# A change to a kernel

A Trainium2 kernel in Tile for eight cores. Each change is traced through the code before it is run; then its result is given, and at the end why.

## The inputs

From the reference program:

~~~python
D_MODEL = 2048
BATCH = 1
SEQ = 512
DEPTH = 1
CHUNK = 64
Q_BLOCK = 128
SB_HEADS = 8
SB_HEAD_DIM = 128
SB_WIDTH = SB_HEADS * SB_HEAD_DIM
SA_HEADS = 8
SA_HEAD_DIM = 128
SA_WIDTH = SA_HEADS * SA_HEAD_DIM
IDX_HEADS = 16
IDX_DIM = 64
TOPK_MAX = 256
RMS_EPS = 1e-6
IN_WIDTH = 4 * SB_WIDTH + 4 * SA_WIDTH + IDX_HEADS * IDX_DIM + IDX_DIM + IDX_HEADS + 2 * D_MODEL
kernel_name = "hybrid_stickbreak_dsa_gated_block"
_drawn_inputs = setup_float32
def setup_float32(seed: int = 0) -> dict:
    key = jax.random.key(0)
    ks = jax.random.split(key, 7)
    x = jax.random.normal(ks[0], (BATCH, SEQ, D_MODEL), jnp.float32)
    norm_gain = 1.0 + 0.01 * jax.random.normal(ks[1], (DEPTH, D_MODEL), jnp.float32)
    w_in = jax.random.normal(ks[2], (DEPTH, D_MODEL, IN_WIDTH), jnp.float32) * D_MODEL ** -0.5
    w_branch_sb = jax.random.normal(ks[3], (DEPTH, SB_WIDTH, D_MODEL), jnp.float32) * SB_WIDTH ** -0.5
    w_branch_sa = jax.random.normal(ks[4], (DEPTH, SA_WIDTH, D_MODEL), jnp.float32) * SA_WIDTH ** -0.5
    w_out = jax.random.normal(ks[5], (DEPTH, D_MODEL, D_MODEL), jnp.float32) * D_MODEL ** -0.5
    final_norm_gain = 1.0 + 0.01 * jax.random.normal(ks[6], (D_MODEL,), jnp.float32)
    return {"x": x, "norm_gain": norm_gain, "w_in": w_in, "w_branch_sb": w_branch_sb,
            "w_branch_sa": w_branch_sa, "w_out": w_out, "final_norm_gain": final_norm_gain}
def setup_float32(seed=0):
    import zlib
    import numpy as np
    out = dict(_drawn_inputs(seed))
    spreads = {}
    factors = {'norm_gain': 3.462, 'final_norm_gain': 5.574}
    for name, (base, spread) in spreads.items():
        noise = np.random.default_rng([zlib.crc32(name.encode()), seed]).standard_normal(out[name].shape)
        drawn = base * np.exp(spread * noise) if base else spread * noise
        out[name] = __import__('jax').numpy.asarray(drawn.astype(out[name].dtype))
    for name, factor in factors.items():
        out[name] = (out[name] * factor).astype(out[name].dtype)
    return out
def setup_inputs():
    return {k: jnp.asarray(v).astype(jnp.bfloat16) for k, v in setup_float32(0).items()}
~~~

## The kernel

This version passes the check below.

~~~python
import numpy as np
import concourse.bass as bass
from concourse import mybir
from concourse.libnrt import PhysicalAddress, get_dma_mask_from_physical
from concourse.masks import make_identity
from concourse.replica_groups import logical_to_physical_core_id
BF = mybir.dt.bfloat16
F32 = mybir.dt.float32
ACT = mybir.ActivationFunctionType
ALU = mybir.AluOpType
AX = mybir.AxisListType
GROUPS = [list(range(8))]
NEG = -1.0e30
GONE = -3.0e38
GONE_T = -2.0e38
def input_shard_spec():
    cols = ("core_a", "core_b", "hbm")
    return {
        "x": (None, cols, None),
        "w_branch_sb": (None, None, cols),
        "w_branch_sa": (None, None, cols),
        "w_out": (None, None, cols),
        "final_norm_gain": (cols,),
    }
def kernel(tc, ins, outs):
    nc = tc.nc
    x, w_in, out = ins["x"][0], ins["w_in"][0], outs[0][0]
    P, S, D, KT = 128, 512, 2048, 16
    wv_all = w_in.rearrange("(k p) c -> p k c", p=P)
    pid_s = nc.sync.partition_id()
    slopes = np.exp2(-(np.arange(8, dtype=np.float32) + 1.0))
    cst_np = np.zeros((8, P, 4), np.float32)
    cst_np[:, :, 0] = slopes[:, None]
    cst_np[:, :, 1] = (64.0 * (np.arange(8) + 1.0))[:, None]
    cst_d = nc.inline_tensor(cst_np, name="percore")
    with tc.sbuf_pool(name="const", bufs=1) as cp, tc.sbuf_pool(name="act", bufs=1) as ap, \
            tc.sbuf_pool(name="wts", bufs=4) as wp, tc.sbuf_pool(name="tmp", bufs=2) as tp, \
            tc.psum_pool(name="mm", bufs=3) as mmp, tc.psum_pool(name="tps", bufs=2) as tpp, \
            tc.psum_pool(name="at", bufs=2) as atp, tc.psum_pool(name="acc", bufs=1) as accp:
        G_SB, G_SA = 9296, 11344
        xown = tp.tile([64, D], BF, name="xown", bufs=1)
        nc.sync.dma_start(out=xown[:], in_=x[:, :])
        gnat = cp.tile([KT, P], BF, name="gnat")
        nc.sync.dma_start(out=gnat[:], in_=ins["norm_gain"][0].rearrange("(k p) -> k p", p=P))
        w_kw = cp.tile([P, KT, 80], BF, name="w_kw")
        nc.sync.dma_start(out=w_kw[:], in_=wv_all[:, :, 9216:9296])
        def load_w(col0, stride=P, after=None):
            t = wp.tile([P, KT, P], BF, tag="w", name="w_in")
            if after is not None:
                nc.gpsimd.tensor_copy(out=t[0:1, 0, 0:1], in_=after)
            nc.sync.dma_start(out=t[:], in_=wv_all[:, :, bass.ds(pid_s * stride + col0, P)])
            return t
        w_qi = wp.tile([P, KT, P], BF, tag="w", name="w_qi")
        def load_qi(k0, k1):
            nc.sync.dma_start(out=w_qi[:, k0:k1, :], in_=wv_all[:, k0:k1, bass.ds(pid_s * P + 8192, P)])
        cst = cp.tile([P, 16], F32, name="cst")
        nc.sync.dma_start(out=cst[:, 0:4], in_=cst_d[bass.ds(pid_s, 1), :, :].rearrange("o p f -> (o p) f"))
        load_qi(0, 4)
        ident = cp.tile([P, P], BF, name="ident")
        make_identity(nc, ident[:])
        ET = mybir.EngineType
        order = tc.manual_schedule(engines={ET.PE, ET.Activation, ET.DVE})
        order.__enter__()
        early = tc.manual_schedule(engines={ET.Pool, ET.SP})
        early.__enter__()
        warm = atp.tile([P, S], F32, tag="at", name="warm")
        def warmup(n):
            for _ in range(n):
                nc.tensor.matmul(warm[:, 0:P], lhsT=ident[:], rhs=ident[:], start=True, stop=True)
        warmup(10)
        xo = cp.tile([P, KT, 64], BF, name="xo")
        xops = [tpp.tile([P, 8, P], BF, tag="tps", name="xops") for _ in range(2)]
        def x_transposes(k0, k1):
            for k in range(k0, k1):
                nc.tensor.transpose(xops[k // 8][:, k % 8, 0:64], xown[:, k * P:(k + 1) * P], ident[0:64, 0:64])
        x_transposes(0, 8)
        nc.vector.tensor_copy(out=xo[:, 0:4, :], in_=xops[0][:, 0:4, 0:64])
        nc.scalar.copy(out=w_qi[0:1, 4, 0:1], in_=xops[0][0:1, 7, 0:1])
        load_qi(4, 8)
        gps = accp.tile([P, 8, P], BF, tag="acc", name="gps")
        nc.tensor.transpose(gps[:, 0, 0:KT], gnat[:], ident[0:KT, 0:KT])
        gT = cp.tile([P, KT], F32, name="gT")
        nc.vector.tensor_copy(out=gT[:], in_=gps[:, 0, 0:KT])
        x_transposes(8, 16)
        xgf = cp.tile([P, KT, 64], F32, tag="t_w_branch_sb", name="xgf")
        xg2 = cp.tile([P, 2, KT, 64], BF, name="xg2")
        for g in range(2):
            ks = slice(8 * g, 8 * g + 8)
            nc.vector.tensor_tensor(out=xgf[:, ks], in0=xops[g][:, :, 0:64],
                                    in1=gT[:, ks].unsqueeze(2).to_broadcast([P, 8, 64]), op=ALU.mult)
            nc.scalar.copy(out=xg2[:, 0, ks], in_=xgf[:, ks])
            if g == 0:
                nc.scalar.copy(out=xo[:, 4:8, :], in_=xops[0][:, 4:8, 0:64])
                nc.scalar.copy(out=w_qi[0:1, 8, 0:1], in_=xo[0:1, 4, 0:1])
                load_qi(8, 16)
        wq2 = cp.tile([P, 2, KT, P], BF, tag="big_e", name="wq2")
        def fold_wq(c):
            for j in range(5):
                k = 4 * c + j
                if j < 4:
                    nc.vector.tensor_scalar(out=wq2[:, 0, k, :], in0=w_qi[:, k, :], scalar1=gT[:, k:k + 1],
                                            scalar2=None, op0=ALU.mult)
                if j > 0:
                    nc.vector.scalar_tensor_tensor(out=wq2[:, 1, k - 1, :], in0=w_qi[:, k - 1, :],
                                                   scalar=gT[:, k - 1:k], in1=wq2[:, 0, k - 1, :], op0=ALU.mult,
                                                   op1=ALU.subtract)
        fold_wq(0)
        nc.vector.tensor_copy(out=xo[:, 8:16, :], in_=xops[1][:, :, 0:64])
        xR = cp.tile([P, 4, 8, 4, 64], BF, tag="big_d", name="xR")
        xov = xo[:].rearrange("p (c k) f -> p c (k f)", c=4)
        with tc.collective(replica_groups=GROUPS, shared_outs=[xR[:]], sems=4, stream="x") as cc:
            def send_x(c):
                return cc.remote_dma_broadcast_einops(xR[:, c].rearrange("p r k f -> p r (k f)"), xov[:, c],
                                                      remote_sem=cc.sems[c], repeat="R p f -> S p R f")
            inc = [send_x(0), send_x(1)]
            identf = cp.tile([P, P], F32, name="identf")
            make_identity(nc, identf[:])
            onesf = cp.tile([P, P], F32, name="onesf")
            nc.gpsimd.memset(onesf[:], 1.0)
            epst = cp.tile([P, 16], F32, name="epst")
            nc.gpsimd.memset(epst[:], -0.5)
            dist = cp.tile([P, S], F32, name="dist")
            nc.gpsimd.iota(dist[:], pattern=[[-1, S]], base=384, channel_multiplier=1,
                           allow_small_or_imprecise_dtypes=True)
            kio = cp.tile([64, S], F32, name="kio")
            nc.gpsimd.iota(kio[:], pattern=[[1, S]], base=0, channel_multiplier=0, allow_small_or_imprecise_dtypes=True)
            nv = cp.tile([64, S], F32, name="nv")
            nc.gpsimd.tensor_scalar(out=nv[:], in0=kio[:], scalar1=cst[0:64, 1:2], scalar2=None, op0=ALU.is_ge)
            inc += [send_x(2), send_x(3)]
            nc.gpsimd.tensor_tensor(out=xg2[:, 1], in0=xgf[:], in1=xg2[:, 0], op=ALU.subtract)
            for c in range(4):
                cc.wait_inc(cc.sems[c], inc[c], acquire=[xR[:, c]])
        def xr(k):
            return xR[:, k // 4, :, k % 4, :]
        xT = cp.tile([P, KT, S], BF, tag="big_b", name="xT")
        def gain_x(k, eng):
            dst = xT[:, k, :].rearrange("p (r f) -> p r f", r=8)
            if eng == "v":
                nc.vector.tensor_scalar(out=dst, in0=xr(k), scalar1=gT[:, k:k + 1], scalar2=None, op0=ALU.mult)
            else:
                nc.scalar.activation(out=dst, in_=xr(k), func=ACT.Copy, scale=gT[:, k:k + 1])
        ssq_t = cp.tile([64, 16], F32, name="ssq")
        ssq = ssq_t[:, 0:1]
        sq = cp.tile([64, D], BF, tag="t_w_branch_sa", name="sq")
        nc.scalar.activation(out=sq[:], in_=xown[:], func=ACT.Square, accum_out=ssq)
        ms_t = cp.tile([64, 16], F32, name="ms")
        ms = ms_t[:, 0:1]
        rso_t = cp.tile([64, 16], F32, name="rso")
        rso = rso_t[:, 0:1]
        dg = cp.tile([64, 64], F32, name="dg")
        fold_wq(1)
        nc.vector.tensor_scalar(out=ms, in0=ssq, scalar1=1.0 / D, scalar2=1e-6, op0=ALU.mult, op1=ALU.add)
        nc.gpsimd.tensor_tensor(out=rso, in0=ms, in1=epst[0:64, 0:1], op=ALU.pow)
        kst = ap.tile([P, 8, 2, 64], BF, name="kst")
        nc.gpsimd.memset(kst[64:128, :, 1, :], 0.0)
        w_ksb = wp.tile([P, KT, P], BF, tag="w", name="w_in")
        nc.vector.tensor_copy(out=w_ksb[0:1, 0, 0:1], in_=wq2[0:1, 1, 7, 0:1])
        nc.sync.dma_start(out=w_ksb[:], in_=wv_all[:, :, bass.ds(pid_s * P + 1024, P)])
        fold_wq(2)
        nc.vector.tensor_scalar(out=dg[:], in0=identf[0:64, 0:64], scalar1=rso, scalar2=None, op0=ALU.mult)
        gain_x(2, "v")
        gain_x(3, "v")
        fold_wq(3)
        for c in range(4):
            gain_x(4 * c, "a")
            gain_x(4 * c + 1, "a")
        bias = cp.tile([P, S], F32, name="bias")
        nc.scalar.activation(out=bias[:], in_=dist[:], func=ACT.Abs, scale=cst[:, 0:1])
        esel = cp.tile([P, P], BF, name="esel")
        nc.gpsimd.tensor_scalar(out=esel[:], in0=ident[:], scalar1=NEG, scalar2=None, op0=ALU.mult)
        ipair = cp.tile([P, 64], F32, name="ipair")
        nc.gpsimd.tensor_tensor(out=ipair[:], in0=identf[:, 0:64], in1=identf[:, 64:128], op=ALU.add)
        mneg = cp.tile([64, S], F32, name="mneg")
        nc.gpsimd.tensor_scalar(out=mneg[:], in0=nv[:], scalar1=NEG, scalar2=None, op0=ALU.mult)
        warmup(22)
        pk = atp.tile([P, S], F32, tag="at", name="pk")
        def pk_half(l):
            for k in range(KT):
                nc.tensor.matmul(pk[0:80, 0:64], lhsT=w_kw[:, k, :], rhs=xg2[:, l, k, :],
                                 start=(l == 0 and k == 0), stop=(l == 1 and k == KT - 1))
        ps_qi = mmp.tile([P, S], F32, tag="mm", name="ps_qi")
        def qi_chunk(c):
            for k in range(4 * c, 4 * c + 4):
                for l in range(2):
                    nc.tensor.matmul(ps_qi[:], lhsT=wq2[:, l, k, :], rhs=xr(k), start=(k == 0 and l == 0),
                                     stop=(k == KT - 1 and l == 1))
        qi_chunk(0)
        qi_chunk(1)
        pk_half(0)
        qi_chunk(2)
        pk_half(1)
        rown = cp.tile([P, 64], F32, name="rown")
        rps = atp.tile([P, S], F32, tag="at", name="rps")
        nc.tensor.matmul(rps[:, 0:64], lhsT=onesf[0:64, :], rhs=dg[:], start=True, stop=True)
        nc.vector.tensor_copy(out=rown[:], in_=rps[:, 0:64])
        kf = ap.tile([64, 64], F32, name="kf")
        nc.vector.tensor_tensor(out=kf[:], in0=pk[0:64, 0:64], in1=rown[0:64, :], op=ALU.mult)
        khl = ap.tile([64, 2, 64], BF, name="khl")
        nc.vector.tensor_copy(out=khl[:, 0, :], in_=kf[:])
        nc.vector.tensor_tensor(out=khl[:, 1, :], in0=kf[:], in1=khl[:, 0, :], op=ALU.subtract)
        wT = ap.tile([P, 2, 64], F32, name="wT")
        for d in range(2):
            nc.vector.tensor_copy(out=wT[64:80, d, :], in_=pk[64:80, 0:64])
        for k in (6, 7, 10, 11, 14, 15):
            gain_x(k, "v")
        qi_chunk(3)
        qhl = ap.tile([P, 2, S], BF, name="qhl")
        nc.scalar.copy(out=qhl[:, 0, :], in_=ps_qi[:])
        nc.vector.tensor_tensor(out=qhl[:, 1, :], in0=ps_qi[:], in1=qhl[:, 0, :], op=ALU.subtract)
        rbc4 = cp.tile([P, 8, 64], F32, name="rbc4")
        rbc = rbc4[:].rearrange("p r f -> p (r f)")
        qst = ap.tile([P, 8, 2, 64], BF, name="qst")
        xresT = cp.tile([P, 2, 8, 64], BF, name="xresT")
        with tc.collective(replica_groups=GROUPS, shared_outs=[qst[:], kst[:], rbc4[:], xresT[:]], sems=4,
                           stream="idx") as cc:
            i3 = cc.remote_dma_broadcast_einops(rbc4[:], rown[:], remote_sem=cc.sems[2], repeat="R p f -> S p R f")
            i1 = cc.remote_dma_broadcast_einops(kst[64:128, :, 0, :], khl[:, 0, :], remote_sem=cc.sems[0],
                                                repeat="R p f -> S p R f")
            i1 += cc.remote_dma_broadcast_einops(kst[0:64], khl[:], remote_sem=cc.sems[0],
                                                 repeat="R p l f -> S p R l f")
            i2 = 0
            for l in range(2):
                for h in range(2):
                    i2 += cc.remote_dma_broadcast_einops(
                        qst[l * 64:(l + 1) * 64, :, h, :],
                        qhl[h * 64:(h + 1) * 64, l, :].rearrange("p (s f) -> p s f", s=8),
                        remote_sem=cc.sems[1], rearrange="R p S f -> S p R f")
            cc.wait_inc(cc.sems[0], i1, acquire=[kst[:]])
            cc.wait_inc(cc.sems[1], i2, acquire=[qst[:]])
            cc.wait_inc(cc.sems[2], i3, acquire=[rbc4[:]])
            i4 = sum(cc.remote_dma_broadcast_einops(xresT[:, j], xo[:].rearrange("p (s j) f -> p j s f", s=8)[:, j],
                                                    remote_sem=cc.sems[3], rearrange="R p S f -> S p R f")
                     for j in range(2))
            cc.wait_inc(cc.sems[3], i4, acquire=[xresT[:]])
        early.__exit__(None, None, None)
        gate_mark = qhl[0:1, 1, 0:1]
        w_qsb = load_w(0, after=gate_mark)
        w_v = cp.tile([P, KT, 2, P], BF, tag="big_c", name="w_v")
        nc.gpsimd.tensor_copy(out=w_v[0:1, 0, 0, 0:1], in_=gate_mark)
        nc.sync.dma_start(out=w_v[:, :, 0, :], in_=wv_all[:, :, bass.ds(pid_s * P + 2048, P)])
        nc.gpsimd.tensor_copy(out=w_v[0:1, 0, 1, 0:1], in_=gate_mark)
        nc.sync.dma_start(out=w_v[:, :, 1, :], in_=wv_all[:, :, bass.ds(pid_s * P + 6144, P)])
        w_zsb = load_w(3072, after=gate_mark)
        w_ksa = load_w(5120, after=gate_mark)
        w_qsa = load_w(4096)
        w_zsa = load_w(7168)
        wg = [load_w((G_SB if i < 2 else G_SA) + (i % 2) * P, stride=256) for i in range(4)]
        clock = [0.0]
        deferred = []
        def defer(us, fn):
            deferred.append((clock[0] + us, len(deferred), fn))
        def run_deferred():
            while True:
                due = sorted([d for d in deferred if d[0] <= clock[0]])
                if not due:
                    return
                deferred.remove(due[0])
                due[0][2]()
        def scaled(ps, out_ap, scale=1.0):
            raw = tp.tile([P, S], F32, tag="raw", name="raw")
            nc.scalar.activation(out=raw[:], in_=ps[:], func=ACT.Copy, scale=scale)
            nc.gpsimd.tensor_tensor(out=out_ap, in0=raw[:], in1=rbc, op=ALU.mult)
        def proj(w, name, done):
            ps = mmp.tile([P, S], F32, tag="mm", name="ps_" + name)
            for k in range(KT):
                nc.tensor.matmul(ps[:], lhsT=w[:, k, :], rhs=xT[:, k, :], start=(k == 0), stop=(k == KT - 1))
                yield 0.262
            done(ps)
        HS = 128.0 ** -0.5
        res = {}
        def qk(w, name, scale):
            t = ap.tile([P, S], BF, name=name)
            res[name] = t
            return proj(w, name, lambda ps: scaled(ps, t[:], scale))
        def zproj(w, name):
            t = ap.tile([P, S], F32, name=name)
            res[name] = t
            def done(ps):
                zt = tp.tile([P, S], F32, tag="e0", name="zt")
                scaled(ps, zt[:])
                def act():
                    th = tp.tile([P, S], F32, tag="zth", name="zth")
                    nc.scalar.activation(out=th[:], in_=zt[:], func=ACT.Tanh, scale=0.5)
                    nc.gpsimd.tensor_tensor(out=th[:], in0=th[:], in1=zt[:], op=ALU.mult)
                    nc.gpsimd.tensor_tensor(out=t[:], in0=th[:], in1=zt[:], op=ALU.add)
                defer(2.0, act)
            return proj(w, name, done)
        gts = [ap.tile([P, 2, S], F32, name="gt%d" % b) for b in range(2)]
        def gate(i):
            t = gts[i // 2][:, i % 2, :]
            def done(ps):
                nc.vector.tensor_tensor(out=t, in0=ps[:], in1=rbc, op=ALU.mult)
                defer(1.5, lambda: nc.scalar.activation(out=t, in_=t, func=ACT.Tanh, scale=0.5))
            return proj(wg[i], "g%d" % i, done)
        v = ap.tile([P, 4, 2, P], BF, name="v")
        rstd = cp.tile([P, 16], F32, name="rstd")
        def vproj():
            for tp2 in range(2):
                ps = mmp.tile([P, 2, 256], F32, tag="mm", name="ps_v")
                for tt in range(2):
                    t = tp2 * 2 + tt
                    for k in range(KT):
                        nc.tensor.matmul(ps[:, tt, :], lhsT=xT[:, k, t * P:(t + 1) * P],
                                         rhs=w_v[:, k, :, :].rearrange("p a b -> p (a b)"),
                                         start=(k == 0), stop=(k == KT - 1))
                        yield 0.131
                for tt in range(2):
                    t = tp2 * 2 + tt
                    nc.scalar.activation(out=v[:, t, :, :].rearrange("p a b -> p (a b)"), in_=ps[:, tt, :],
                                         func=ACT.Copy, scale=rstd[:, t:t + 1])
        queue = [qk(w_ksb, "k_sb", 1.0), qk(w_qsb, "q_sb", HS), vproj(), zproj(w_zsb, "z_sb"),
                 qk(w_ksa, "k_sa", 1.0), qk(w_qsa, "q_sa", HS), zproj(w_zsa, "z_sa"),
                 gate(0), gate(1), gate(2), gate(3)]
        queue_left = [len(queue)]
        def fill(us):
            end = clock[0] + us
            while clock[0] < end - 0.01:
                if not queue:
                    clock[0] = end
                    run_deferred()
                    return
                try:
                    clock[0] += next(queue[0])
                except StopIteration:
                    queue.pop(0)
                run_deferred()
        def fill_until(n):
            while len(queue) > n:
                try:
                    clock[0] += next(queue[0])
                except StopIteration:
                    queue.pop(0)
                run_deferred()
        fill(2.6)
        wtp = atp.tile([P, S], F32, tag="at", name="wtp")
        nc.tensor.transpose(wtp[:, 0:16], wT[64:80, :, :].rearrange("p a b -> p (a b)"), identf[64:80, 64:80])
        wsel = ap.tile([P, 8], F32, name="wsel")
        wtv = wtp[:, 0:16].rearrange("p (j h) -> p j h", h=2)
        nc.vector.tensor_copy(out=wsel[0:64, :], in_=wtv[0:64, :, 0])
        nc.vector.tensor_copy(out=wsel[64:128, :], in_=wtv[64:128, :, 1])
        accs = ap.tile([P, S], F32, name="accs")
        for j in range(8):
            dp = atp.tile([P, S], F32, tag="at", name="dp")
            lq = qst[:, j, :, :].rearrange("p a b -> p (a b)")
            nc.tensor.matmul(dp[:], lhsT=lq, rhs=kst[:, :, 0, :], start=True, stop=False)
            nc.tensor.matmul(dp[:], lhsT=lq, rhs=kst[:, :, 1, :], start=False, stop=True)
            rl = tp.tile([P, S], F32, tag="rl", name="rl")
            nc.scalar.activation(out=rl[:], in_=dp[:], func=ACT.Relu)
            if j == 0:
                nc.vector.tensor_scalar(out=accs[:], in0=rl[:], scalar1=wsel[:, 0:1], scalar2=None, op0=ALU.mult)
            else:
                nc.vector.scalar_tensor_tensor(out=accs[:], in0=rl[:], scalar=wsel[:, j:j + 1], in1=accs[:],
                                               op0=ALU.mult, op1=ALU.add)
            fill(0.2)
        fill(1.6)
        sps = accp.tile([64, S], F32, tag="acc", name="sps")
        nc.tensor.matmul(sps[:], lhsT=ipair[:], rhs=accs[:], start=True, stop=True)
        for t in range(4):
            rsc = tp.tile([P, P], F32, tag="rsc", name="rsc")
            nc.vector.tensor_tensor_reduce(out=rsc[:], in0=rbc[:, t * P:(t + 1) * P], in1=identf[:], scale=1.0,
                                           scalar=0.0, op0=ALU.mult, op1=ALU.add, accum_out=rstd[:, t:t + 1])
        work = ap.tile([64, S], F32, name="work")
        nc.vector.tensor_tensor(out=work[:], in0=sps[:], in1=mneg[:], op=ALU.add)
        def topk_round():
            m8 = tp.tile([64, 8], F32, tag="m8", name="m8")
            nc.vector.max(out=m8[:], in_=work[:])
            nc.vector.match_replace(out=work[:], in_to_replace=m8[:], in_values=work[:], imm_value=GONE)
        osb = accp.tile([P, S], F32, tag="acc", name="osb")
        wts = {}
        def pv_transpose(pt, t, eng):
            tps = tpp.tile([P, 4, P], BF, tag="tps", name="ptps")
            for kb in range(t + 1):
                nc.tensor.transpose(tps[:, kb, :], pt[:, kb * P:(kb + 1) * P], ident[:])
            pT = tp.tile([P, 4, P], BF, tag="pT", name="pT")
            if eng == "a":
                nc.scalar.copy(out=pT[:, 0:t + 1, :], in_=tps[:, 0:t + 1, :])
            else:
                nc.vector.tensor_copy(out=pT[:, 0:t + 1, :], in_=tps[:, 0:t + 1, :])
            return pT
        def pv(pT, t, b, ops):
            for kb in range(t + 1):
                nc.tensor.matmul(ops[:, t * P:(t + 1) * P], lhsT=v[:, kb, b, :], rhs=pT[:, kb, :], start=(kb == 0),
                                 stop=(kb == t))
        def sb_first(t):
            n = (t + 1) * P
            zp = atp.tile([P, S], F32, tag="at", name="zp")
            nc.tensor.matmul(zp[:, 0:n], lhsT=res["q_sb"][:, t * P:(t + 1) * P], rhs=res["k_sb"][:, 0:n], start=True,
                             stop=True)
            kp = tp.tile([P, S], F32, tag="kp", name="kp")
            nc.scalar.activation(out=kp[:, 0:n], in_=zp[:, 0:n], func=ACT.Sigmoid, scale=-1.0)
            sg = tp.tile([P, S], F32, tag="sg", name="sg")
            nc.scalar.activation(out=sg[:, 0:n], in_=zp[:, 0:n], func=ACT.Sigmoid)
            for m, other in ((kp, 1.0), (sg, 0.0)):
                nc.gpsimd.affine_select(out=m[:, n - P:n], in_=m[:, n - P:n], pattern=[[-1, P]],
                                        compare_op=ALU.is_gt, fill=other, base=0, channel_multiplier=1)
            wts[t] = (kp, sg)
        def sb_scan(t):
            n = (t + 1) * P
            kp, sg = wts[t]
            af = tp.tile([P, S], F32, tag="af", name="af")
            nc.gpsimd.memset(af[:, n - 1:n], 1.0)
            nc.vector.tensor_tensor_scan(out=af[:, 0:n - 1][:, ::-1], data0=kp[:, 1:n][:, ::-1],
                                         data1=kp[:, 1:n][:, ::-1], initial=1.0, op0=ALU.mult, op1=ALU.bypass)
            wt = tp.tile([P, S], BF, tag="wt", name="wt")
            nc.gpsimd.tensor_tensor(out=wt[:, 0:n], in0=sg[:, 0:n], in1=af[:, 0:n], op=ALU.mult)
            wts[t] = wt
        def sb_last(t):
            pT = pv_transpose(wts[t], t, "a")
            fill(0.8)
            pv(pT, t, 0, osb)
        gob = cp.tile([P, 2, 8, S], BF, tag="big_d", name="gob")
        gosb, gosa = gob[:, 0], gob[:, 1]
        def sb_send():
            go_sb = ap.tile([P, S], BF, name="go_sb")
            nc.vector.scalar_tensor_tensor(out=go_sb[:], in0=osb[:], scalar=0.25, in1=res["z_sb"][:], op0=ALU.mult,
                                           op1=ALU.mult)
            with tc.collective(replica_groups=GROUPS, shared_outs=[gosb], sems=1, stream="osb") as cc:
                i1 = cc.remote_dma_broadcast_einops(gosb, go_sb[:], remote_sem=cc.sems[0], repeat="R p f -> S p R f")
                cc.wait_inc(cc.sems[0], i1, acquire=[gosb])
        def exp_table():
            dummy = tp.tile([1, 16], F32, tag="dummy", name="dummy")
            nc.scalar.activation(out=dummy[:], in_=epst[0:1, :], func=ACT.Exp)
        frs = {1: cp.tile([P, 2, 8, 130], F32, name="fr1")}
        plan = {4: [(sb_first, 0)], 5: [(sb_first, 1)], 6: [(sb_scan, 0), (sb_scan, 1), (sb_first, 2)],
                7: [(sb_last, 0)], 8: [(sb_scan, 2), (sb_first, 3), (sb_last, 1)], 10: [(sb_scan, 3), (sb_last, 2)],
                13: [(sb_last, 3)], 15: [(exp_table,)]}
        for i in range(16):
            topk_round()
            fill(1.5)
            for f, *args in plan.get(i, []):
                f(*args)
        msk = ap.tile([64, S], BF, name="msk")
        nc.vector.scalar_tensor_tensor(out=msk[:], in0=work[:], scalar=GONE_T, in1=nv[:], op0=ALU.is_gt, op1=ALU.max)
        mk = cp.tile([P, 9, S], BF, tag="big_e", name="mk")
        with tc.collective(replica_groups=GROUPS, shared_outs=[mk[:]], sems=1, stream="mask") as cc:
            i1 = cc.remote_dma_broadcast_einops(mk[0:64, 1:9, :], msk[:], remote_sem=cc.sems[0],
                                                repeat="R p f -> S p R f")
            i1 += cc.remote_dma_broadcast_einops(mk[64:128, 0:8, :], msk[:], remote_sem=cc.sems[0],
                                                 repeat="R p f -> S p R f")
            cc.wait_inc(cc.sems[0], i1, acquire=[mk[:]])
        sb_send()
        wb = []
        for nm in ("w_branch_sb", "w_branch_sa"):
            t = cp.tile([P, 8, 256], BF, tag="t_" + nm, name=nm)
            nc.gpsimd.tensor_copy(out=t[0:1, 0, 0:1], in_=gate_mark)
            nc.sync.dma_start(out=t[:], in_=ins[nm][0].rearrange("(k p) c -> p k c", p=P))
            wb.append(t)
        wo = cp.tile([P, KT, 256], BF, tag="big_c", name="wo")
        nc.sync.dma_start(out=wo[:], in_=ins["w_out"][0].rearrange("(k p) c -> p k c", p=P))
        fg = cp.tile([P, 256], BF, name="fg")
        nc.gpsimd.tensor_copy(out=fg[0:1, 0:1], in_=gate_mark)
        nc.sync.dma_start(out=fg[:], in_=ins["final_norm_gain"][:].partition_broadcast(P))
        fill(3.0)
        mrall = cp.tile([P, 4, 8, 2, P], BF, tag="big_a", name="mrall")
        for h in range(4):
            nc.vector.tensor_copy(out=mrall[0:1, h, 0, 0, 0:1], in_=msk[0:1, 0:1])
        for t in range(2):
            nc.vector.tensor_copy(out=frs[1][0:1, t, 0, 0:1], in_=msk[0:1, 0:1])
        osa = accp.tile([P, S], F32, tag="acc", name="osa")
        sa = {}
        def sa_logits(t):
            n = (t + 1) * P
            lp = atp.tile([P, S], F32, tag="at", name="lp")
            nc.tensor.matmul(lp[:, 0:n], lhsT=res["q_sa"][:, t * P:(t + 1) * P], rhs=res["k_sa"][:, 0:n], start=True,
                             stop=False)
            nc.tensor.matmul(lp[:, 0:n], lhsT=esel[:], rhs=mk[:, 2 * t + 1, 0:n], start=False, stop=True)
            lg = tp.tile([P, S], F32, tag="af", name="lg")
            mxt = tp.tile([P, 1], F32, tag="mxt", name="mxt")
            nc.vector.tensor_tensor_reduce(out=lg[:, 0:n], in0=lp[:, 0:n], in1=bias[:, 384 - P * t:384 - P * t + n],
                                           scale=1.0, scalar=GONE, op0=ALU.subtract, op1=ALU.max, accum_out=mxt[:])
            nmx = tp.tile([P, 1], F32, tag="nmx", name="nmx")
            nc.vector.tensor_scalar(out=nmx[:], in0=mxt[:], scalar1=-1.0, scalar2=None, op0=ALU.mult)
            pe = tp.tile([P, S], BF, tag="pe", name="pe")
            sm = tp.tile([P, 1], F32, tag="sm", name="sm")
            nc.scalar.activation(out=pe[:, 0:n], in_=lg[:, 0:n], func=ACT.Exp, bias=nmx[:], accum_out=sm[:])
            sa[t] = (pe, sm)
        def sa_norm(t):
            n = (t + 1) * P
            pe, sm = sa[t]
            rs = tp.tile([P, 1], F32, tag="rs", name="rs")
            nc.vector.reciprocal(out=rs[:], in_=sm[:])
            p2 = tp.tile([P, S], BF, tag="p2", name="p2")
            nc.vector.tensor_scalar(out=p2[:, 0:n], in0=pe[:, 0:n], scalar1=rs[:], scalar2=None, op0=ALU.mult)
            sa[t] = p2
        sa_logits(0)
        sa_logits(1)
        fill(1.6)
        sa_norm(0)
        sa_logits(2)
        sa_norm(1)
        pT0 = pv_transpose(sa[0], 0, "v")
        fill(0.5)
        sa_logits(3)
        pT1 = pv_transpose(sa[1], 1, "v")
        pv(pT0, 0, 1, osa)
        sa_norm(2)
        fill(1.0)
        pv(pT1, 1, 1, osa)
        pT2 = pv_transpose(sa[2], 2, "v")
        sa_norm(3)
        fill(1.0)
        pv(pT2, 2, 1, osa)
        pT3 = pv_transpose(sa[3], 3, "v")
        fill(0.8)
        pv(pT3, 3, 1, osa)
        go_sa = ap.tile([P, S], BF, name="go_sa")
        nc.vector.scalar_tensor_tensor(out=go_sa[:], in0=osa[:], scalar=0.25, in1=res["z_sa"][:], op0=ALU.mult,
                                       op1=ALU.mult)
        with tc.collective(replica_groups=GROUPS, shared_outs=[gosa], sems=1, stream="osa") as cc:
            i1 = cc.remote_dma_broadcast_einops(gosa, go_sa[:], remote_sem=cc.sems[0], repeat="R p f -> S p R f")
            cc.wait_inc(cc.sems[0], i1, acquire=[gosa])
        frs[0] = cp.tile([P, 2, 8, 130], F32, tag="big_e", name="fr0")
        fill_until(0)
        fill(5.0)
        dummy_s = tp.tile([1, 16], F32, tag="dummy", name="dummy_s")
        nc.scalar.activation(out=dummy_s[:], in_=onesf[0:1, 0:16], func=ACT.Sqrt)
        parts = {}
        def branch(b, q):
            ts = slice(q * P, (q + 1) * P)
            ps = mmp.tile([P, S], F32, tag="mm", name="ps_y")
            pv2 = ps[:, 0:256].rearrange("p (d f) -> p d f", d=2)
            for dt in range(2):
                for r in range(8):
                    nc.tensor.matmul(pv2[:, dt, :], lhsT=wb[b][:, r, dt * P:(dt + 1) * P], rhs=gob[:, b, r, ts],
                                     start=(r == 0), stop=(r == 7))
            t1 = tp.tile([P, 2, P], F32, tag="t%d" % b, name="t%d" % b, bufs=3 if b == 0 else 2)
            nc.vector.scalar_tensor_tensor(out=t1[:], in0=gts[b][:, :, ts], scalar=1.0, in1=pv2, op0=ALU.add,
                                           op1=ALU.mult)
            parts[b, q] = t1
        def mix(q):
            mx = ap.tile([P, 2, P], BF, name="mx%d" % q)
            nc.vector.tensor_tensor(out=mx[:], in0=parts[0, q][:], in1=parts[1, q][:], op=ALU.add)
            mr = mrall[:, q]
            with tc.collective(replica_groups=GROUPS, shared_outs=[mr], sems=1, stream="mx%d" % q) as cc:
                i1 = cc.remote_dma_broadcast_einops(mr.rearrange("p r a b -> p r (a b)"),
                                                    mx[:].rearrange("p a b -> p (a b)"), remote_sem=cc.sems[0],
                                                    repeat="R p f -> S p R f")
                cc.wait_inc(cc.sems[0], i1, acquire=[mr])
        pouts = {}
        def out_part(t, d0, d1, pool, tag):
            ps = pool.tile([P, S], F32, tag=tag, name="ps_o")
            po = ps[:, 0:(d1 - d0) * P]
            for k in range(KT):
                nc.tensor.matmul(po, lhsT=mrall[:, t, k // 2, k % 2, :], rhs=wo[:, k, d0 * P:d1 * P],
                                 start=(k == 0), stop=(k == KT - 1))
                if k - 4 in range(d0, d1):
                    nc.tensor.matmul(ps[:, (k - 4 - d0) * P:(k - 3 - d0) * P],
                                     lhsT=xresT[:, k - 4, 2 * t:2 * t + 2, :].rearrange("p r f -> p (r f)"),
                                     rhs=ident[:], start=False, stop=False)
            pouts[t, d0] = po
        eps8 = cp.tile([P, 24], F32, name="eps8")
        nc.gpsimd.memset(eps8[:, 0:8], D * 1e-6 / 8)
        nc.gpsimd.memset(eps8[:, 8:24], D * 1e-6 / 16)
        sts = [ap.tile([P, 130], F32, name="st%d" % t) for t in range(4)]
        sqo = ap.tile([P, 256], BF, name="sqo")
        sos = ap.tile([P, 4, 16], F32, name="sos")
        ros = ap.tile([P, 4, 16], F32, name="ros")
        s8 = ap.tile([P, 16], F32, name="s8")
        ots = [wp.tile([P, 8, 256], BF, tag="w", name="ot%d" % t) for t in range(4)]
        SW = [129, 129, 129, 130]
        def weighted(t, d0, d1):
            nc.vector.scalar_tensor_tensor(out=sts[t][:].bitcast(BF)[:, d0 * P:d1 * P], in0=pouts[t, d0],
                                           scalar=D ** 0.5, in1=fg[:, d0 * P:d1 * P], op0=ALU.mult, op1=ALU.mult)
        def evac(t, d0=0, d1=2):
            nc.scalar.activation(out=sqo[:, 0:(d1 - d0) * P], in_=pouts[t, d0], func=ACT.Square,
                                 accum_out=sts[t][:, 128 + d0:129 + d0])
            weighted(t, d0, d1)
        def finish_stat(t):
            fr = frs[t // 2][:, t % 2]
            w = SW[t] - 128
            nc.vector.tensor_tensor_reduce(out=s8[:, 0:8 * w].rearrange("p (r a) -> p r a", a=w),
                                           in0=fr[:, :, 128:128 + w],
                                           in1=eps8[:, 8 * w - 8:16 * w - 8].rearrange("p (r a) -> p r a", a=w),
                                           scale=1.0, scalar=0.0, op0=ALU.add, op1=ALU.add,
                                           accum_out=sos[:, t, 0:1])
            nc.scalar.activation(out=sos[:, t, 1:2], in_=sos[:, t, 0:1], func=ACT.Sqrt)
            nc.vector.reciprocal(out=ros[:, t, 0:1], in_=sos[:, t, 1:2])
        def finish_scale(t):
            ro, ot = ros[:, t, 0:1], ots[t]
            frb = frs[t // 2][:, t % 2].bitcast(BF)
            for lo, mid, hi in (((0, 5, 8),) if t < 3 else ((0, 2, 3), (3, 5, 6), (6, 7, 8))):
                nc.vector.tensor_scalar(out=ot[:, lo:mid], in0=frb[:, lo:mid, 0:256], scalar1=ro, scalar2=None,
                                        op0=ALU.mult)
                nc.scalar.activation(out=ot[:, mid:hi], in_=frb[:, mid:hi, 0:256], func=ACT.Copy, scale=ro)
                nc.sync.dma_start(out=out[t * P:(t + 1) * P, lo * 256:hi * 256],
                                  in_=ot[:, lo:hi].rearrange("p a b -> p (a b)"))
        for q in range(3):
            branch(0, q)
            branch(1, q)
            mix(q)
        def routes(arm):
            me = arm.logical % 8
            phys = [logical_to_physical_core_id(arm.logical - me + r, arm.node_id_4, trn_type="TRN2")
                    for r in range(8)]
            masks = [get_dma_mask_from_physical(p, phys[0]) for p in phys]
            return me, masks, [bin(m).count("1") for m in masks], PhysicalAddress.from_phys(phys[0],
                                                                                           node_id=arm.node_id_4)
        def keep(cc, t, arr, lanes, sends=1):
            fr = frs[t // 2][:, t % 2]
            nc.gpsimd.tensor_copy(out=fr[:, 0, 0:SW[t]], in_=sts[t][:, 0:SW[t]])
            cc.wait_inc(cc.sems[arr], sends * sum(lanes[1:]), acquire=[fr])
        def send(cc, t, arr, loc, me, masks, pa, lo=0, hi=None):
            hi = hi or SW[t]
            cc.remote_dma(frs[t // 2][:, t % 2, me, lo:hi], sts[t][:, lo:hi], remote_sem=cc.sems[arr], pid=pa.pnc,
                          routing_id=pa.rid, dma_engine_mask=masks[me], local_sem=cc.sems[loc])
        out_part(0, 0, 2, atp, "at")
        evac(0)
        with tc.collective(replica_groups=GROUPS, shared_outs=[frs[0][:, 0]], sems=2, stream="f0") as cc:
            for arm in tc.SwitchCoreId([ET.Pool], n=128):
                me, masks, lanes, pa = routes(arm)
                if me == 0:
                    cc.wait_entry_barrier(synchronizes=[frs[0][:, 0]])
                    keep(cc, 0, 0, lanes)
                else:
                    send(cc, 0, 0, 1, me, masks, pa)
                    cc.wait_inc(cc.sems[1], lanes[me], acquire_for_writing=[sts[0][:]])
        branch(0, 3)
        branch(1, 3)
        mix(3)
        out_part(1, 0, 2, mmp, "mm")
        out_part(2, 0, 2, mmp, "mm")
        out_part(3, 0, 1, mmp, "mm")
        out_part(3, 1, 2, atp, "at")
        with tc.collective(replica_groups=GROUPS, shared_outs=[frs[0][:, 1], frs[1][:]], sems=4, stream="f") as cc, \
                tc.manual_schedule(engines={ET.Pool, ET.SP}):
            for arm in tc.SwitchCoreId([ET.Pool, ET.DVE, ET.Activation, ET.SP], n=128):
                me, masks, lanes, pa = routes(arm)
                if me == 0:
                    cc.wait_entry_barrier(synchronizes=[frs[0][:, 1], frs[1][:]])
                    finish_stat(0)
                    finish_scale(0)
                    evac(1)
                    keep(cc, 1, 0, lanes)
                    evac(2)
                    keep(cc, 2, 1, lanes)
                    evac(3, 0, 1)
                    finish_stat(1)
                    finish_scale(1)
                    evac(3, 1, 2)
                    keep(cc, 3, 2, lanes, 2)
                    finish_stat(2)
                    finish_scale(2)
                    finish_stat(3)
                    finish_scale(3)
                else:
                    for t in range(1, 3):
                        evac(t)
                        send(cc, t, t - 1, 3, me, masks, pa)
                    evac(3, 0, 1)
                    send(cc, 3, 2, 3, me, masks, pa, 0, 64)
                    evac(3, 1, 2)
                    send(cc, 3, 2, 3, me, masks, pa, 64, 130)
                    cc.wait_inc(cc.sems[3], 4 * lanes[me], acquire_for_writing=[st[:] for st in sts[1:]])
        order.__exit__(None, None, None)
~~~

## The check

Each version is built for the chip and then run in the instruction-level simulator with its race detector on. The run must end, and the outputs must be finite and agree with the reference within bounds. A version can fail by a data race, a semaphore race, a deadlock, NaN or inf, wrong values, a read of memory that it has not written, or a refusal by the build. The simulator fills memory that was never written with NaN and refuses most reads of bytes that still belong to an earlier tile. Tile gives a tile its slot at its first write; tiles of one tag take their slots in the order in which the code first writes them, while other ready work may be reordered; a deadlock over slots is found when the kernel is built.

## Change 1, to the kernel above

~~~diff
--- before.py
+++ after.py
@@ -557,7 +557,7 @@
         ros = ap.tile([P, 4, 16], F32, name="ros")
         s8 = ap.tile([P, 16], F32, name="s8")
         ots = [wp.tile([P, 8, 256], BF, tag="w", name="ot%d" % t) for t in range(4)]
-        SW = [129, 129, 129, 130]
+        SW = [129, 130, 130, 130]
         def weighted(t, d0, d1):
             nc.vector.scalar_tensor_tensor(out=sts[t][:].bitcast(BF)[:, d0 * P:d1 * P], in0=pouts[t, d0],
                                            scalar=D ** 0.5, in1=fg[:, d0 * P:d1 * P], op0=ALU.mult, op1=ALU.mult)
@@ -574,8 +574,8 @@
                                            scale=1.0, scalar=0.0, op0=ALU.add, op1=ALU.add,
                                            accum_out=sos[:, t, 0:1])
             nc.scalar.activation(out=sos[:, t, 1:2], in_=sos[:, t, 0:1], func=ACT.Sqrt)
+        def finish_scale(t):
             nc.vector.reciprocal(out=ros[:, t, 0:1], in_=sos[:, t, 1:2])
-        def finish_scale(t):
             ro, ot = ros[:, t, 0:1], ots[t]
             frb = frs[t // 2][:, t % 2].bitcast(BF)
             for lo, mid, hi in (((0, 5, 8),) if t < 3 else ((0, 2, 3), (3, 5, 6), (6, 7, 8))):
@@ -617,10 +617,9 @@
         branch(0, 3)
         branch(1, 3)
         mix(3)
-        out_part(1, 0, 2, mmp, "mm")
-        out_part(2, 0, 2, mmp, "mm")
-        out_part(3, 0, 1, mmp, "mm")
-        out_part(3, 1, 2, atp, "at")
+        for t in range(1, 4):
+            out_part(t, 0, 1, *((atp, "at") if t < 3 else (accp, "acc")))
+            out_part(t, 1, 2, mmp, "mm")
         with tc.collective(replica_groups=GROUPS, shared_outs=[frs[0][:, 1], frs[1][:]], sems=4, stream="f") as cc, \
                 tc.manual_schedule(engines={ET.Pool, ET.SP}):
             for arm in tc.SwitchCoreId([ET.Pool, ET.DVE, ET.Activation, ET.SP], n=128):
@@ -629,26 +628,25 @@
                     cc.wait_entry_barrier(synchronizes=[frs[0][:, 1], frs[1][:]])
                     finish_stat(0)
                     finish_scale(0)
-                    evac(1)
-                    keep(cc, 1, 0, lanes)
-                    evac(2)
-                    keep(cc, 2, 1, lanes)
+                    evac(1, 0, 1)
+                    evac(1, 1, 2)
+                    keep(cc, 1, 0, lanes, 2)
+                    evac(2, 0, 1)
+                    finish_stat(1)
+                    evac(2, 1, 2)
+                    keep(cc, 2, 1, lanes, 2)
+                    finish_scale(1)
                     evac(3, 0, 1)
-                    finish_stat(1)
-                    finish_scale(1)
+                    finish_stat(2)
                     evac(3, 1, 2)
                     keep(cc, 3, 2, lanes, 2)
-                    finish_stat(2)
                     finish_scale(2)
                     finish_stat(3)
                     finish_scale(3)
                 else:
-                    for t in range(1, 3):
-                        evac(t)
-                        send(cc, t, t - 1, 3, me, masks, pa)
-                    evac(3, 0, 1)
-                    send(cc, 3, 2, 3, me, masks, pa, 0, 64)
-                    evac(3, 1, 2)
-                    send(cc, 3, 2, 3, me, masks, pa, 64, 130)
-                    cc.wait_inc(cc.sems[3], 4 * lanes[me], acquire_for_writing=[st[:] for st in sts[1:]])
+                    for t in range(1, 4):
+                        for d in range(2):
+                            evac(t, d, d + 1)
+                            send(cc, t, t - 1, 3, me, masks, pa, 64 * d, 64 + 66 * d)
+                    cc.wait_inc(cc.sems[3], 6 * lanes[me], acquire_for_writing=[st[:] for st in sts[1:]])
         order.__exit__(None, None, None)
~~~

### Trace

1. The diff, hunk by hunk.
 - `SW` becomes `[129, 130, 130, 130]`: record widths in `sts[t]` and `frs` for t = 1, 2.
 - The `reciprocal` into `ros[:, t, 0:1]` moves from the end of `finish_stat` to the head of `finish_scale`.
 - `out_part` for t = 1..3 splits into two 128-column halves. The d=0 halves use `at` (t = 1, 2) or `acc` (t = 3); the d=1 halves use `mm`.
 - Core 0: `evac` is halved for t = 1, 2, `keep` takes `sends` = 2 on sems 0 and 1, and `finish_stat`/`finish_scale` interleave differently.
 - Peers: two sends per t (columns 0:64 and 64:130), and the final local wait is `6 * lanes[me]`.

2. PSUM slots. The pools are `mm` 3, `tps` 2, `at` 2 and `acc` 1, so 8 banks with no change. In `at` the late order is lp(0..3), ps_o(0), ps_o(1,0), ps_o(2,0). Both slots are free once the `lp` reads end. ps_o(0) takes one and ps_o(1,0) the other. ps_o(2,0) needs ps_o(0) released. Its readers are the Square and `weighted` of `evac(0)`, written before the `f0` block and before `branch(0, 3)`. Could ScalarE or VectorE be stuck behind something that needs ps_o(2,0)? In their fixed order `evac(0)` precedes every arm instruction that reads the new halves, so the edge points backwards and closes.

3. `mm`, three slots: branch(0,2), branch(1,2), branch(0,3), branch(1,3), ps(1,1), ps(2,1), ps(3,1). Each branch tile is released by its `t1` `scalar_tensor_tensor`, and all of those are written before the new `out_part` loop. ps(3,1) reuses a branch slot as well, since the last three tiles need only the branch tiles gone. No new half has to wait for an `evac` inside the arms.

4. `acc`, one slot: gps, sps, osb, osa, then ps_o(3,0). The last reader of `osa` is the `go_sa` instruction, far earlier. The new tile `[P, S]` F32 is 512 × 4 = 2048 bytes, one bank. It fits.

5. Matmul indices. For d0=0, d1=1, `po = ps[:, 0:128]`; the residual matmul fires when `k - 4 in range(0, 1)`, so k = 4, at columns 0:128. For d0=1, d1=2 it fires at k = 5, with `(k - 4 - d0) * P` = 0, again 0:128, and `xresT[:, 1, ...]`. The weights are `wo[:, k, 128:256]`. Every half has k=0 with `start` true over the same columns. The Trainium skill says a starting matmul clears the bits of its whole bank; could one half clear another's partial sum? The halves are in separate tiles, hence separate banks. Closed. `pouts` keys (t,0) and (t,1) are written before `evac(t, d, d + 1)` reads them; no use of (1,0) or (2,0) as a 256-wide output remains.

6. Halved `evac`. `evac(t,0,1)` writes bf16 0:128 of `sts[t]`, floats 0:64, plus float 128. `evac(t,1,2)` writes bf16 128:256, floats 64:128, plus float 129. The union is 0:130, exactly the tile width of `[P, 130]`. `fg[:, d0 * P:d1 * P]` matches. `sqo[:, 0:128]` is rewritten by ScalarE only, as scrap output. The accumulator outputs are fp32.

7. Peer sends. With d=0, lo=0 and hi = 64 + 0 = 64; with d=1, lo=64 and hi = 64 + 66 = 130. `hi or SW[t]` keeps the nonzero value. Does the second `evac` overwrite bytes the first send still reads? It writes floats 64:128 and 129, while the first send reads 0:64: disjoint. Float 128, written by the first half, is carried by the second send, which follows it. The destination `frs[...][:, t % 2, me, lo:hi]` is within 130.

8. Semaphores. For t=1, sems[0] receives two increments of `masks[me]` lanes from each of seven peers. `keep(cc, 1, 0, lanes, 2)` waits `2 * sum(lanes[1:])`, the full count, so partial landings cannot satisfy it. The same holds for t=2 on sems[1] and t=3 on sems[2]. No arrival semaphore is shared between t values. Locally a peer makes 3 × 2 = 6 sends on sems[3] and waits `6 * lanes[me]`; old total 4, new total 6. It balances. `acquire_for_writing` still lists `sts[1:]`.

9. `keep` copies `sts[t][:, 0:130]` into `fr[:, 0, 0:130]` on GpSimd. Both halves of t are evacuated before each `keep`: 1,0 and 1,1 before keep 1; 2,0 and 2,1 before keep 2; 3,0 and 3,1 before keep 3. No unwritten column is read.

10. `finish_stat` with w = 2: `s8[:, 0:16]`, `fr[:, :, 128:130]` and `eps8[:, 8:24]` viewed as 8 × 2. The `eps8` entries 8:24 are set to D·1e-6/16, and sixteen of them sum to D·1e-6. For t = 0, w = 1 gives `eps8[:, 0:8]`, unchanged. The sum covers both column halves of all eight records, so it equals the whole row's sum of squares.

11. Moved reads. finish_stat(1) follows keep 1, finish_stat(2) follows keep 2, finish_stat(3) follows keep 3. Each `finish_scale(t)` follows `finish_stat(t)`, so the reciprocal reads `sos[:, t, 1:2]` after its Sqrt; columns are per t. `s8` is rewritten only by VectorE as scrap. finish_scale(0) comes at once after finish_stat(0). `ots` are first written in order 0, 1, 2, 3.

12. Can core 0 lock? VectorE reaches finish_stat(1) and waits for GpSimd's wait in keep 1, which needs evac(1) halves (earlier) and the peers' sends. Peers' loops wait on their own evacuations and core 0's entry, never on core 0's later evacuations. evac(2,1,2), behind finish_stat(1) on VectorE and ScalarE, is needed only by keep 2, which is behind keep 1. There is no cycle. TensorE finishes all halves without arm evacuations (steps 2 to 4).

13. Engine pairs on one bank: Square on ScalarE and `weighted` on VectorE read the same half; tile dependencies serialise them, and TensorE writes other banks at that time. The operands are the same kinds as in the already halved t=3.

14. Weighing. No fault was found. The riskiest new access is GpSimd's acquire of two-part records for t = 1, 2, closed by `sends * sum(lanes[1:])` with 2 and by the send bounds 0:64 and 64:130. Next is ps_o(2,0) reusing a slot in `at`, closed by `evac(0)` preceding it. What remains open is unprinted behaviour of the collective with more sends. The forecast is a pass.

Verdict before the run: it passes the check (chance of passing: 90 in 100).

### Result

The version passed the check.

## Why change 1 passed

A near version deadlocked:

~~~text
concourse.bass_interp.DeadlockException: Deadlock detected!
Tile ps_o_1633 (needed by I-1634, InstMatmult from kernel.py::544) is waiting for a slot of tag 'at' of pool 'at' (bufs=2); all of that tag's slots are held by ps_o_1561, ps_o_1597.
If the tiles on a line above must be live at the same time, raise bufs= for their tag or give some of them another tag.
Core 0, ins I-1635, InstMatmult from kernel.py::544 deadlocked waiting for instruction I-1634, InstMatmult from kernel.py::544 to start in instruction I-1635
Core 0, ins I-1636, InstMatmult from kernel.py::544 deadlocked waiting for instruction I-1635, InstMatmult from kernel.py::544 to start in instruction I-1636
[cut]
~~~

From that version to this one:

~~~diff
--- before.py
+++ after.py
@@ -619,5 +619,5 @@
         mix(3)
         for t in range(1, 4):
-            out_part(t, 0, 1, atp, "at")
+            out_part(t, 0, 1, *((atp, "at") if t < 3 else (accp, "acc")))
             out_part(t, 1, 2, mmp, "mm")
         with tc.collective(replica_groups=GROUPS, shared_outs=[frs[0][:, 1], frs[1][:]], sems=4, stream="f") as cc, \
~~~

The place most likely to break was PSUM slot reuse by the halved outputs. `out_part` for t = 1..3 stands before the `SwitchCoreId` block, while the readers of those tiles, `evac(t, d, d + 1)`, stand inside its arms. So all six halves must be live together, without waiting for any arm `evac`. The line that ensures it is `*((atp, "at") if t < 3 else (accp, "acc"))`: two halves in `at` (bufs=2), one in `acc` (bufs=1), three in `mm` (bufs=3). What they replace is already drained by earlier code: the read of the last `lp`, `evac(0)`, the branch tiles' `t1` reads, and `go_sa`'s read of `osa`.

The near version put all three d=0 halves in `at`. Its message says `ps_o_1633` waits for a slot of `at` held by `ps_o_1561` and `ps_o_1597`. The names step by 36, as two 17-matmul halves plus two tiles would, so these are likely t = 3, 1 and 2. Releasing t = 1 needs an arm's `evac(1, 0, 1)`, but the same arm also holds `evac(3, 0, 1)`, which reads t = 3. The rule is the message's slot count, together with Tile scheduling a conditional block as one unit. The printed part of the message does not show that last link. The deadlock is a build finding, so nothing reached a chip.

The trace in hindsight. The forecast was right. Steps 2 to 4 decided it: "No new half has to wait for an `evac` inside the arms" is exactly what the near version broke, and step 4 gives t = 3 the slot of `acc`. Step 12 is false in "waits for GpSimd's wait in keep 1": as called here, `cc.wait_inc` only declares a count and holds no engine; VectorE's later read of the acquired `fr` is what waits, for 2 × `sum(lanes[1:])` and for GpSimd's copy into it. The "waits" of step 8 are such declarations too. Step 12's conclusion of no cycle stands. Step 14 ranks the record acquire first and wrongly calls it a GpSimd access, though GpSimd's copy comes before the `wait_inc` and the reads that wait are VectorE's and ScalarE's; the near run shows the slot of the third d=0 half was the tighter place. The pass settles, for the simulator, the doubt left there about the collective with more sends. How the chip behaves was not run.

To carry over. When PSUM outputs written before a Tile switch are split into more tiles that are read only inside its arms, count the tiles of each tag live together against `bufs`, and check that each older tile in those slots is drained before the switch.
